# A change to a kernel

A Trainium2 kernel in raw Bass for eight cores. Each change is traced through the code before it is run; then its result is given, and at the end why.

## The inputs

From the reference program:

~~~python
D_MODEL = 4096
BATCH = 4
SEQ = 2048
DEPTH = 1
MIX_WIDTH = D_MODEL
HEAD_DIM = 128
CONV_WIDTH = MIX_WIDTH // 2
GMLP_WIDTH = MIX_WIDTH - CONV_WIDTH
CONV_GROUPS = CONV_WIDTH // HEAD_DIM
GMLP_HEADS = GMLP_WIDTH // HEAD_DIM
CONV_K = 3
CHUNK = 128
D_FF = 4 * D_MODEL
IN_PROJ_WIDTH = 3 * CONV_WIDTH + 2 * GMLP_WIDTH
EPS = 1e-5
kernel_name = "hybrid_shortconv_gmlp_block"
def setup_inputs(seed: int = 0) -> dict:
    key = jax.random.key(seed)
    ks = jax.random.split(key, 13)
    f32 = jnp.float32
    x = jax.random.normal(ks[0], (BATCH, SEQ, D_MODEL), f32)
    mix_norm_g = 1.0 + 0.02 * jax.random.normal(ks[1], (DEPTH, D_MODEL), f32)
    w_in = jax.random.normal(ks[2], (DEPTH, D_MODEL, IN_PROJ_WIDTH), f32) * D_MODEL ** -0.5
    conv_w = jax.random.normal(ks[3], (DEPTH, CONV_K, CONV_WIDTH), f32) * CONV_K ** -0.5
    spatial_w = jax.random.normal(ks[4], (DEPTH, GMLP_HEADS, CHUNK, CHUNK), f32) * (0.5 * CHUNK ** -0.5)
    spatial_b = 1.0 + 0.02 * jax.random.normal(ks[5], (DEPTH, GMLP_HEADS, CHUNK), f32)
    conv_out_norm_g = 1.0 + 0.02 * jax.random.normal(ks[6], (DEPTH, CONV_WIDTH), f32)
    gmlp_out_norm_g = 1.0 + 0.02 * jax.random.normal(ks[7], (DEPTH, GMLP_WIDTH), f32)
    w_out = jax.random.normal(ks[8], (DEPTH, MIX_WIDTH, D_MODEL), f32) * MIX_WIDTH ** -0.5
    mlp_norm_g = 1.0 + 0.02 * jax.random.normal(ks[9], (DEPTH, D_MODEL), f32)
    w_up = jax.random.normal(ks[10], (DEPTH, D_MODEL, D_FF), f32) * D_MODEL ** -0.5
    w_down = jax.random.normal(ks[11], (DEPTH, D_FF, D_MODEL), f32) * D_FF ** -0.5
    final_norm_g = 1.0 + 0.02 * jax.random.normal(ks[12], (D_MODEL,), f32)
    return {"x": x, "mix_norm_g": mix_norm_g, "w_in": w_in, "conv_w": conv_w,
            "spatial_w": spatial_w, "spatial_b": spatial_b,
            "conv_out_norm_g": conv_out_norm_g, "gmlp_out_norm_g": gmlp_out_norm_g,
            "w_out": w_out, "mlp_norm_g": mlp_norm_g, "w_up": w_up, "w_down": w_down,
            "final_norm_g": final_norm_g}
~~~

## The kernel

This version passes the check below. Parts that the changes do not touch are left out, as marked.

~~~python
import numpy as np
from contextlib import ExitStack
import concourse.bass as bass
import concourse.mybir as mybir
from concourse.bass_utils import run_bass_kernel_spmd
F32 = mybir.dt.float32
BF16 = mybir.dt.bfloat16
AF = mybir.ActivationFunctionType
ALU = mybir.AluOpType
AXX = mybir.AxisListType.X
D = 4096
TOK = 1024
NT = 8
KC = 32
CW = 2048
DFF = 16384
EPS = 1e-5
NP = DFF // 256
KN = 6
NK = 10
NPP = NP - KN * NK
NPL = 2 * NPP
NPAR = 112
NWARM = 44
XTW = TOK + 2
NQ = 2 * NK
LASTQ = 2 * NQ - 1
KBX = [(0, 4), (4, 8), (8, 16), (16, 24), (24, 32)]
XS = [(0, 4), (4, 8), (8, 12), (12, 14)]
UP_FIRST = (5, 2, 6, 1, 3, 4, 7)
UP_ORDER = (1, 6, 7, 5, 2, 3, 4)
OPS = (3, 5, 4, 2, 1, 6, 7)
ORDER = (0, 1, 4, 5, 2, 3, 6, 7)
class Steps:
    def __init__(self, nc, es, known):
        self.nc, self.es, self.known = nc, es, known
        self.sems, self.count, self.seen = {}, {}, {}
    def sem(self, name):
        if name not in self.sems:
            self.sems[name] = self.es.enter_context(self.nc.semaphore(name))
            self.count[name] = 0
        return self.sems[name]
    def one(self, name, *key, by=1):
        s = self.sem(name)
        self.count[name] += by
        assert (name, key) not in self.seen, (name, key)
        self.seen[name, key] = self.count[name]
        return s, by
    def dma(self, name, *key):
        return self.one(name, *key, by=16)
    def at(self, name, *key):
        s = self.sem(name)
        return s, self.known[name, key] if self.known else 1
# ... lines 54 to 60 left out
    def spatial(hd):
        return [(("s", hd, h), ("dve_in", "bias", hd, h)) for h in range(2)]
# ... lines 63 to 91 left out
        for half in (1, 0):
# ... lines 93 to 106 left out
        for half in range(2):
# ... lines 108 to 111 left out
GROUPS = psum_groups()
BANK = {k: i % 8 for i, (k, _) in enumerate(GROUPS)}
BANK_FREE = {GROUPS[i][0]: GROUPS[i - 8][1] for i in range(8, len(GROUPS))}
def build(known):
    nc = bass.Bass("TRN2", target_bir_lowering=False)
    dt_in = lambda n, s: nc.dram_tensor(n, s, F32, kind="ExternalInput").ap()
# ... lines 118 to 130 left out
    w_d = dt_in("w_d", [NK * 16, 128, KN * 512])
    w_pl = dt_in("w_pl", [8, 128, NPL * 512])
    out = nc.dram_tensor("out", [TOK, D], F32, kind="ExternalOutput").ap()
    h_d = nc.dram_tensor("h_d", [8, 128, 4096], F32).ap()
    hh_d = nc.dram_tensor("hh_d", [4, 128, 4096], F32).ap()
    a7_d = [[nc.dram_tensor("a7_d%d_%d" % (k, h), [128, 7 * KN * 256], BF16).ap() for h in range(2)]
            for k in range(NK)]
    m_d = [[nc.dram_tensor("m_d%d_%d" % (i, j), [128, 2048], F32).ap() for j in range(4)] for i in range(2)]
    al_d = nc.dram_tensor("al_d", [NPL, 128, TOK], BF16).ap()
    with ExitStack() as es:
        sb = lambda n, s, d: es.enter_context(nc.sbuf_tensor(n, s, d))
        st = Steps(nc, es, known)
        one, dma, at = st.one, st.dma, st.at
        AB_BYTES = 65536 + KC * XTW * 2
        T_BYTES = 46 * 1024
        AB = sb("AB", [128, AB_BYTES // 4], F32)
        TT = sb("TT", [128, T_BYTES // 4], F32)
        WS = sb("ws", [128, 8192], F32)
# ... lines 149 to 152 left out
        ps = [es.enter_context(nc.psum_tensor("ps%d" % i, [128, 512], F32)) for i in range(8)]
        def view(t, lo, n, dt=F32):
            ap = t[:, lo // 4:(lo + n * (4 if dt == F32 else 2) + 3) // 4]
            return ap if dt == F32 else ap.bitcast(dt)[:, 0:n]
        slots = [view(WS, i * 8192, 4096, BF16) for i in range(4)] + \
                [view(TT, 16384 + i * 8192, 4096, BF16) for i in range(2)]
        yT = view(AB, 0, 32768, BF16).rearrange("p (c t) -> p c t", t=TOK)
        XT = view(AB, 65536, KC * XTW, BF16).rearrange("p (c t) -> p c t", t=XTW)
        X2 = view(AB, 65536, 32768, BF16).rearrange("p (c t) -> p c t", t=TOK)
# ... lines 162 to 199 left out
        a21 = view(TT, 13312, 512, BF16)
        ah = [view(t_, lo, 7 * KN * 256, BF16) for t_, lo in ((TT, 11264), (AB, 12288))]
        ah3 = [a.rearrange("p (o i t) -> p o i t", i=KN, t=256) for a in ah]
        AH_CUT = [slice(0, 4 * KN * 256), slice(4 * KN * 256, 7 * KN * 256)]
        W_AT = [[(AB, lo) for lo in (0, 6144, 33792, 39936, 46080, 52224, 58368)],
                [(TT, 32768), (TT, 38912)] + [(WS, 6144 * i) for i in range(5)]]
        wdb = [[view(t_, lo, KN * 512, BF16) for t_, lo in W_AT[s]] for s in range(2)]
        wop = [{3: w[0], 5: w[1], 2: w[2], 4: w[3], 1: w[4], 6: w[5], 7: w[6]} for w in wdb]
        AL_AT = [[(WS, 2048 * i) for i in range(NPL)],
                 [(AB, lo) for lo in (58368, 60416, 62464, 8192, 10240)] + [(TT, 45056), (WS, 30720), (TT, 8192)]]
        al = [[view(t_, lo, TOK, BF16) for t_, lo in p] for p in AL_AT]
        PL_AT = [[(TT, 24576), (TT, 16384), (WS, 16384), (WS, 24576)],
                 [(AB, lo) for lo in (0, 33792, 41984, 50176)]]
        wpl = [[view(t_, lo, NPL * 512, BF16) for t_, lo in p] for p in PL_AT]
        mg = view(TT, 0, 2048)
        mgt = [mg[:, i * 512:(i + 1) * 512] for i in range(4)]
        hs = view(TT, 8192, 512)
        junk2 = view(AB, 64512, 512, BF16)
        gf1 = [view(TT, 45056, 512), view(WS, 30720, 512)]
        hu = [view(TT, 0, 1024), view(TT, 4096, 1024)]
        gf2 = view(TT, 11264, 2048)
        HH_AT = [(TT, 19456), (AB, 12288), (AB, 20480), (WS, 0), (WS, 8192), (WS, 16384), (TT, 32768)]
        hh = [view(t_, lo, 2048).rearrange("p (b c) -> p b c", c=512) for t_, lo in HH_AT]
        g1 = pcol[:, 0:32]
        ga = pcol[:, 32:48]
        gb = pcol[:, 48:64]
# ... lines 226 to 241 left out
        def slot_of(i):
            if i >= UP0:
                p = (i - UP0) // 2
                return (p % 3 if p < NP - 4 else p % 2) * 2 + i % 2
            return i % 4
        half_cols = lambda h: slice(h * 512, (h + 1) * 512)
        pcs = lambda p: slice(p * 342, (p + 1) * 342)
        def blk(Q):
            return Q // 2 if Q < NQ else 2 * NK - 1 - Q // 2
        def at_acc(b, t):
            return acc[:, b, t, :]
        def turn_done(db):
            return [at("turn%d" % t, db) for t in range(NT)]
        def acc_of(dl, m, tp):
            return {3: (2 * dl + 1, tp), 5: (2 * dl + 1, tp), 4: (2 * dl, tp + 4), 2: (2 * dl, tp + 4),
                    1: (2 * dl + 1, tp + 4), 6: (2 * dl + 1, tp + 4), 7: (2 * dl, tp)}[m]
        def mend_tiles(j):
            g, odd = j // 2, j % 2
            dl, tp = g // 4, g % 4
            return dl, tp, [(0, tp + 4, 1), (1, tp + 4, 3)] if odd else [(1, tp, 2), (0, tp, 0)]
        FQ = [(b, t0) for dl in range(2) for half in range(2) for t0 in (2 * half, 2 * half + 4)
              for b in (2 * dl, 2 * dl + 1)]
        def sync_program(e):
            for k in range(4):
                e.dma_start(out=xst[k], in_=xT[k]).then_inc(*dma("x%d" % k, k))
                e.dma_start(out=fst[1][:, half_cols(k)], in_=w_kq[0][:, half_cols(k)]).then_inc(*dma("w0a%d" % k))
            e.dma_start(out=fst[0], in_=w_kq[0][:, 2048:4096]).then_inc(*dma("w0b"))
            for k in (4, 5):
                e.dma_start(out=xst[k], in_=xT[k]).then_inc(*dma("x%d" % k, k))
            def bias_load(hd):
                e.dma_start(out=biasb[hd % 2], in_=sp_b[hd].partition_broadcast(128)).then_inc(
                    *dma("bias%d" % (hd % 2), hd))
# ... lines 274 to 279 left out
            def x_load(db):
                e.dma_start(out=xr[db % 2], in_=x[:, db * 512:(db + 1) * 512].rearrange(
                    "(t p) c -> p t c", p=128)).then_inc(*dma("xr%d" % (db % 2), db))
                e.dma_start(out=g2b[db % 2], in_=g2r[db * 512:(db + 1) * 512].partition_broadcast(128)).then_inc(
                    *dma("g2b%d" % (db % 2), db))
            def turn(db, t):
                e.wait_ge(*at("dve_out", "x2", db, t))
                e.dma_start_transpose(out=X2[:, db * 4:db * 4 + 4, t * 128:(t + 1) * 128], in_=x2t[t]).then_inc(
                    *dma("turn%d" % t, db))
# ... lines 289 to 292 left out
            for db in range(8):
# ... lines 294 to 300 left out
                e.wait_ge(*at("dve_out", "o", db, 0, 7))
                e.dma_start(out=h_d[db].rearrange("p (t c) -> p t c", c=512), in_=xr[db % 2]).then_inc(
                    *dma("h_store%d" % (db % 2), db))
            def store_plain(p):
                quad = {11: A7[1], 22: A7[2], 12: A7[5], 21: A7[6]} if p % 2 else \
                    {11: A7[3], 22: A7[4], 12: a12, 21: a21}
                e.wait_ge(*at("act_up", "q11", p))
                for i, (n, c, h) in enumerate(((11, 0, 0), (21, 0, 1), (12, 1, 0), (22, 1, 1))):
                    if p > 0:
                        e.wait_ge(*at("al_st%d" % i, p - 1))
                    e.dma_start(out=al_d[2 * p + c][:, half_cols(h)], in_=quad[n]).then_inc(*dma("al_st%d" % i, p))
            def store_seven(p):
                k, i = divmod(p - NPP, KN)
                e.wait_ge(*at("dve_up", "a7", p, 7))
                for h in range(2):
                    src = at7_last if p == NP - 1 else at7
                    e.dma_start(out=a7_d[k][h].rearrange("p (o i t) -> p o i t", i=KN, t=256)[:, :, i, :],
                                in_=src[:, :, h * 256:(h + 1) * 256]).then_inc(
                        *dma("a7_last%d" % h if p == NP - 1 else "a7_st%d" % h, p))
            def half_load(h, k, n):
                for c in range(2):
                    if n > 0:
                        e.wait_ge(*at("pe_dn", "m", n, h, (2, 7)[c], 1))
                    e.dma_start(out=ah[h][:, AH_CUT[c]], in_=a7_d[k][h][:, AH_CUT[c]]).then_inc(
                        *dma("ah%d" % (2 * h + c), n))
            for p in range(NP):
                if p == NP - 2:
# ... lines 328 to 330 left out
                    e.dma_start(out=view(WS, 0, NPL * 1024, BF16).rearrange("p (c t) -> p c t", t=TOK),
                                in_=al_d.rearrange("c p t -> p c t")).then_inc(*dma("al", 0))
                if p < NPP:
                    store_plain(p)
# ... lines 335 to 340 left out
            store_seven(NP - 1)
            e.wait_ge(*at("pe_dn", "p22", 0, 3))
            half_load(0, 0, 0)
            for h in range(2):
                e.wait_ge(*at("a7_last%d" % h, NP - 1))
            def hh_load(i):
                t = ORDER[i]
                e.dma_start(out=hh[i % 7], in_=hh_d[:, :, t * 512:(t + 1) * 512].rearrange("b p c -> p b c")).then_inc(
                    *dma("hh%d" % (i % 7), i))
            for Q in range(1, LASTQ - 1, 2):
                if Q != NQ - 1:
                    for h in range(2):
                        half_load(h, blk(Q + 1), Q)
            e.wait_ge(*at("pe_dn", "m", LASTQ - 1, 1, 7, 1))
            e.wait_ge(*at("dve_dn", "mend_g", 15, 1))
            for c in range(NPL):
                e.dma_start(out=al[1][c], in_=al_d[c]).then_inc(*dma("al", 1 + c))
            e.wait_ge(*at("pe_dn", "m", LASTQ, 0, 7, 1))
            e.dma_start(out=gf2, in_=fin_g[2048:4096].partition_broadcast(128)).then_inc(*dma("gf2"))
            for i in range(2):
                e.wait_ge(*at("hh_st%d" % i, 15))
            hh_load(0)
            e.wait_ge(*at("pe_dn", "m", LASTQ, 1, 7, 1))
            for i in range(1, 7):
                hh_load(i)
            def store(t, c0, src):
                w = src.shape[1] * src.shape[2]
                first = (t, c0) == (ORDER[0], 0)
                e.dma_start(out=out[t * 128:(t + 1) * 128, c0:c0 + w].rearrange("p (b c) -> p b c", c=512),
                            in_=src).then_inc(*dma("out_first" if first else "out", t, c0))
# ... lines 371 to 391 left out
        def pool_program(e):
            def w_load(i):
                e.dma_start(out=slots[slot_of(i)], in_=order[i]).then_inc(*dma("slot%d" % slot_of(i), i))
            def first_x(k):
                if k >= 8:
                    e.wait_ge(*at("act_in", "x_sq", k - 8))
                e.dma_start(out=xst[k % 8], in_=xT[k]).then_inc(*dma("xp%d" % (k % 8), k))
            def first_half(i):
                e.dma_start(out=slots[1][:, i * 2048:(i + 1) * 2048], in_=w_kq[1][:, i * 2048:(i + 1) * 2048]).then_inc(
                    *dma("w1%s" % "vu"[i]))
# ... lines 402 to 443 left out
            def pair_load(p):
                for f in range(2):
                    i = UP0 + 2 * p + f
                    old = p - 3 if p < NP - 2 else p - 2
                    if old == 0:
                        e.wait_ge(*at("pe_up", "up", 0, 7))
                    elif old > 0:
                        e.wait_ge(*at("pe_up", "up", old, (3, 4)[f]))
                    w_load(i)
            e.wait_ge(*at("h_store1", 7))
            e.wait_ge(*at("act_out", "sq", 7, 7))
            e.wait_ge(*at("dve_out", "x2", 7, 7))
            for p in range(2, NP - 2):
                pair_load(p)
            def plain_load(n, b):
                e.dma_start(out=wpl[n][b], in_=w_pl[4 * n + b]).then_inc(*dma("wpl%d" % b, n))
            e.wait_ge(*at("pe_up", "up", NP - 5, 4))
            plain_load(0, 1)
            plain_load(0, 0)
            pair_load(NP - 2)
            pair_load(NP - 1)
            def wd_load(Q):
                n, k, dl = Q // NQ, blk(Q), Q % 2
                for j in (0, 2, 1, 3):
                    if Q >= 2:
                        e.wait_ge(*at("pe_dn", "m", Q - 2, 1, (3, 5, 2, 4)[j], 1))
                    elif Q == 1 and j >= 2:
                        e.wait_ge(*at("pe_dn", "p22", 1, 3))
                    e.dma_start(out=wdb[Q % 2][j], in_=w_d[k * 16 + (2 * n + dl) * 4 + j]).then_inc(
                        *dma("wd%d_%d" % (Q % 2, j), Q))
            e.wait_ge(*at("pe_up", "up", NP - 1, 6))
            wd_load(0)
            e.wait_ge(*at("pe_up", "up", NP - 1, 4))
            plain_load(0, 3)
            plain_load(0, 2)
            def untangle(dl, half):
                for tp in (2 * half, 2 * half + 1):
                    e.wait_ge(*at("dve_dn", "acc", LASTQ - 1 + dl, half, 7, tp % 2))
                    t12, t21, t11, t22 = at_acc(2 * dl + 1, tp), at_acc(2 * dl, tp + 4), at_acc(2 * dl, tp), \
                        at_acc(2 * dl + 1, tp + 4)
                    e.tensor_tensor(out=t11, in0=t11, in1=t12, op=ALU.subtract).then_inc(*one("pool_dn", 11, dl, tp))
                    e.tensor_tensor(out=t21, in0=t21, in1=t12, op=ALU.subtract).then_inc(*one("pool_dn", 21, dl, tp))
                    e.wait_ge(*at("pool_dn", 21, dl, tp))
                    e.tensor_tensor(out=t22, in0=t22, in1=t21, op=ALU.subtract).then_inc(*one("pool_dn", 22, dl, tp))
            for Q in range(LASTQ):
                if Q % 2 == 0 and Q not in (0, NQ):
                    e.wait_ge(*at("ah1", Q - 1))
                wd_load(Q + 1)
            untangle(0, 0)
            e.wait_ge(*at("pe_dn", "m", LASTQ - 1, 1, 7, 1))
            for b in range(4):
                plain_load(1, b)
            untangle(0, 1)
            untangle(1, 0)
            untangle(1, 1)
            e.wait_ge(*at("gf2"))
            for t in ORDER:
                e.wait_ge(*at("act_dn", "last", t, 1))
# ... lines 502 to 504 left out
        def act_program(e):
# ... lines 506 to 518 left out
            def root(dst, src, width, bias, *key):
                e.activation(out=dst, in_=src, func=AF.Sqrt, scale=1.0 / width, bias=bias).then_inc(*one(*key))
            def u_gelu(hd, p):
                g = gu[hd % 4][:, half_cols(p)]
                e.wait_ge(*at("dve_in", "u", hd, p))
                e.activation(out=g, in_=g, func=AF.Gelu_apprx_tanh).then_inc(*one("act_in", "u", hd, p))
            def v_gelu(n, t, src):
                e.activation(out=gv[:, t, :], in_=src, func=AF.Gelu_apprx_tanh, scale=inv8[:, t:t + 1]).then_inc(
                    *one("act_in", "v", n, t))
            def spatial(hd):
                for h in range(2):
                    e.wait_ge(*at("dve_in", "gate", hd, h))
                    if hd > 0:
                        e.wait_ge(*at("dve_in", "ysq", hd - 1, h))
                    e.activation(out=sq[h], in_=tb[h], func=AF.Square).then_inc(*one("act_in", "ysq", hd, h))
                    e.activation(out=yT[:, 16 + hd, half_cols(h)], in_=tb[h], func=AF.Copy,
                                 scale=gb[:, hd:hd + 1]).then_inc(*one("act_in", "y", hd, h))
# ... lines 536 to 584 left out
            def copy(src, dst, *key):
                e.activation(out=dst, in_=src, func=AF.Copy).then_inc(*one("act_up", *key))
            def relu(src, dst, *key):
                e.activation(out=dst, in_=src, func=AF.Relu).then_inc(*one("act_up", *key))
            def square(src, dst, *key):
                e.activation(out=dst, in_=src, func=AF.Square).then_inc(*one("act_up", *key))
            def quads(p):
                if p < NPP and p % 2:
                    return {11: A7[1], 22: A7[2], 12: A7[5], 21: A7[6]}
                a = A7_LAST if p == NP - 1 else A7
                return {11: a[3], 22: a[4], 12: a12, 21: a21}
# ... lines 596 to 607 left out
            for p in range(1, NP):
                A, B, C = [ps[BANK[n, p]][:] for n in "ABC"]
# ... lines 610 to 645 left out
            def spill(dl, half):
                for tp in (2 * half, 2 * half + 1):
                    e.wait_ge(*at("dve_dn", "acc", NQ - 2 + dl, half, 7, tp % 2))
                    e.dma_start(out=m_d[dl][tp].rearrange("p (b t c) -> p b t c", b=2, c=512),
                                in_=acc[:, 2 * dl:2 * dl + 2, tp:tp + 5:4, :]).then_inc(*dma("md%d" % (4 * dl + tp)))
            def hs_load(j, n):
                dl, tp, tiles = mend_tiles(j)
                b, t = 2 * dl + tiles[n][0], tiles[n][1]
                if n or j:
                    e.wait_ge(*at("dve_dn", "mend_h", *((j, 0) if n else (j - 1, 1))))
                e.dma_start(out=hs, in_=h_d[b][:, t * 512:(t + 1) * 512]).then_inc(*dma("hs", j, n))
            def mend_load(j):
                dl, tp, tiles = mend_tiles(j)
                if j % 8 == 0:
                    for b in (2 * dl, 2 * dl + 1):
                        if j:
                            e.wait_ge(*at("dve_dn", "mend_g", j - 1, 1))
                        e.dma_start(out=gf1[b % 2], in_=fin_g[b * 512:(b + 1) * 512].partition_broadcast(128)).then_inc(
                            *dma("gf1_%d" % (b % 2), j))
                if j % 2 == 0:
                    for n in range(2):
                        if j > 0:
                            e.wait_ge(*at("hh_st%d" % n, j - 1))
                    e.wait_ge(*at("md%d" % (4 * dl + tp)))
                    e.dma_start(out=mg, in_=m_d[dl][tp]).then_inc(*dma("mg", j))
                hs_load(j, 0)
            def mend(j):
                dl, tp, tiles = mend_tiles(j)
                for n, (bo, t, i) in enumerate(tiles):
# ... lines 675 to 680 left out
                    if n == 0:
                        hs_load(j, 1)
                    e.wait_ge(*at("dve_dn", "mend_g", j, n))
                    e.dma_start(out=hh_d[b][:, t * 512:(t + 1) * 512], in_=mgt[i]).then_inc(*dma("hh_st%d" % n, j))
            def h_load(i):
                b, t0 = FQ[i]
                if i >= 2:
                    e.wait_ge(*at("dve_dn", "fold", i - 2, 1))
                e.dma_start(out=hu[i % 2], in_=h_d[4 + b][:, t0 * 512:(t0 + 2) * 512]).then_inc(*dma("hu%d" % (i % 2), i))
            for Q in (NQ - 2, NQ - 1):
                spill(Q % 2, 0)
                spill(Q % 2, 1)
            mend_load(0)
            for j in range(16):
                mend(j)
                if j < 15:
                    mend_load(j + 1)
            for n in range(2):
                e.wait_ge(*at("hh_st%d" % n, 15))
            for i in range(10):
                h_load(i)
            def finish(t):
                i = ORDER.index(t)
                e.wait_ge(*at("dve_dn", "inv", t))
                e.wait_ge(*at("hh%d" % (i % 7), i))
                e.activation(out=hh[i % 7], in_=hh[i % 7], func=AF.Copy, scale=fin8[:, t:t + 1]).then_inc(
                    *one("act_dn", "x", t))
                e.wait_ge(*at("pool_dn", "g", t))
                v = acc[:, 0:2, t, :]
                e.activation(out=v, in_=v, func=AF.Copy, scale=fin8[:, t:t + 1]).then_inc(*one("act_dn", "low", t))
            junk_free = ("act_dn", "mend", 15, 1)
            for i, (t, b) in enumerate([(t, b) for t in ORDER for b in range(4)]):
                if i in (0, 1, 4, 5, 8, 9):
                    h_load(10 + 2 * (i // 4) + i % 4)
                e.wait_ge(*at("dve_dn", "last", t, b))
                e.wait_ge(*at(*junk_free))
                junk_free = ("act_dn", "last", t, b)
                e.activation(out=junk2, in_=at_acc(b, t), func=AF.Square,
                             accum_out=statp[:, t * 8 + 4 + b:t * 8 + 5 + b]).then_inc(*one("act_dn", "last", t, b))
                u = ORDER[i // 4 - 1]
                if b == 1 and i > 4:
                    e.wait_ge(*at("dve_dn", "sum", u))
                    root(fin8[:, u:u + 1], fin8[:, u:u + 1], D, EPS, "act_dn", "root", u)
                if b == 2 and i > 4:
                    finish(u)
            t = NT - 1
# ... lines 727 to 736 left out
        def dve_program(e):
            def add(dst, a, b, key, op=ALU.add):
                e.tensor_tensor(out=dst, in0=a, in1=b, op=op).then_inc(*one(*key))
# ... lines 740 to 776 left out
            def u_scale(hd, p, src):
                e.tensor_tensor(out=gu[hd % 4][:, half_cols(p)], in0=src, in1=inv_bc[:, 2 + p * 512:514 + p * 512],
                                op=ALU.mult).then_inc(*one("dve_in", "u", hd, p))
            def u_piece(hd, p):
                e.wait_ge(*at("pe_in", "u", hd, p))
                if p == 0:
                    e.wait_ge(*at("dve_in", "gate", hd - 4, 1))
                u_scale(hd, p, ps[BANK["u", hd, p]][:])
# ... lines 785 to 862 left out
            def x2_scale(db, t):
                if db > 0:
                    e.wait_ge(*at("turn%d" % t, db - 1))
                e.scalar_tensor_tensor(out=x2t[t], in0=xr[db % 2][:, t, :], scalar=guard[:, t:t + 1], in1=g2b[db % 2],
                                       op0=ALU.mult, op1=ALU.mult).then_inc(*one("dve_out", "x2", db, t))
            def x_sum(n, i0, i1):
                r = slice(i0, i1)
                o, a, b, op = {1: (S1, x11, x22, ALU.add), 6: (S6, x11, x12, ALU.add), 7: (S7, x21, x22, ALU.add),
                               3: (x12, x12, x22, ALU.subtract), 4: (x21, x21, x11, ALU.subtract)}[n]
                e.tensor_tensor(out=o[:, r], in0=a[:, r], in1=b[:, r], op=op).then_inc(*one("dve_up", "x", n, i0))
            def w_sum(p, n):
                f0, f1 = [slots[slot_of(UP0 + 2 * p + f)] for f in range(2)]
                b11, b12, b21, b22 = f0[:, 0:2048], f0[:, 2048:4096], f1[:, 0:2048], f1[:, 2048:4096]
                s1, s2, s5 = wsum[p % 2]
                o, a, b, op = {5: (s5, b11, b12, ALU.add), 2: (s2, b21, b22, ALU.add), 1: (s1, b11, b22, ALU.add),
                               6: (b21, b21, b11, ALU.subtract), 7: (b12, b12, b22, ALU.subtract)}[n]
                e.tensor_tensor(out=o, in0=a, in1=b, op=op).then_inc(*one("dve_up", "w", p, n))
            def w_here(p):
                for i in (UP0 + 2 * p, UP0 + 2 * p + 1):
                    e.wait_ge(*at("slot%d" % slot_of(i), i))
            LAST_X = [((6, 0), (6, 1)), ((6, 2), (6, 3)), ((7, 0), (7, 1)), ((7, 2),), (), (), (), ()]
# ... lines 884 to 953 left out
            def mlp_scale():
                e.reduce_sum(out=tmp8, in_=statp[:].rearrange("p (t b) -> p t b", b=8), axis=AXX).then_inc(
                    *one("dve_up", "scale", 0))
                e.wait_ge(*at("dve_up", "scale", 0))
                e.tensor_scalar(out=tmp8, in0=tmp8, scalar1=1.0 / D, scalar2=EPS, op0=ALU.mult, op1=ALU.add).then_inc(
                    *one("dve_up", "scale", 1))
                for i in range(2):
                    e.wait_ge(*at("dve_up", "scale", 1 + i))
                    add(tmp8, tmp8, guard, ("dve_up", "scale", 2 + i), ALU.mult)
                e.wait_ge(*at("dve_up", "scale", 3))
                e.reciprocal(out=inv2m, in_=tmp8).then_inc(*one("dve_up", "inv2m"))
            M = {n: ps[BANK["up", 0, n]][:] for n in UP_FIRST}
# ... lines 966 to 1004 left out
            def next_sum(p, n):
                if p + 1 < NP:
                    if n == 1:
                        w_here(p + 1)
                    if n in (1, 2, 5):
                        e.wait_ge(*at("pe_up", "up", p - 1, n))
                    w_sum(p + 1, n)
            for p in range(1, NP):
                A, B, C, E = [ps[BANK[n, p]][:] for n in "ABCE"]
# ... lines 1014 to 1039 left out
            def wd_sum(Q, n):
                o = wop[Q % 2]
                r, a, b, op = {6: (6, 2, 3, ALU.add), 3: (3, 3, 5, ALU.subtract), 1: (1, 2, 5, ALU.add),
                               7: (7, 4, 5, ALU.add), 4: (4, 4, 2, ALU.subtract)}[n]
                if n == 6:
                    for j in range(4):
                        e.wait_ge(*at("wd%d_%d" % (Q % 2, j), Q))
                    if Q >= 2:
                        e.wait_ge(*at("pe_dn", "m", Q - 2, 1, 7, 1))
                add(o[r], o[a], o[b], ("dve_dn", "w", Q, n), op)
            def evict(dst, src, *key):
                e.tensor_copy(out=dst, in_=src).then_inc(*one(*key))
            for dl in range(2):
                for tp in range(4):
                    pa, pb = ps[BANK["pa", dl, tp]][:], ps[BANK["pb", dl, tp]][:]
                    t12 = at_acc(2 * dl + 1, tp)
                    e.wait_ge(*at("pe_dn", "p12", dl, tp))
                    evict(t12, pa, "dve_dn", "p12", dl, tp)
                    e.wait_ge(*at("pe_dn", "p21", dl, tp))
                    e.wait_ge(*at("dve_dn", "p12", dl, tp))
                    add(at_acc(2 * dl, tp + 4), pb, t12, ("dve_dn", "p21", dl, tp))
                    e.wait_ge(*at("pe_dn", "p11", dl, tp))
                    evict(at_acc(2 * dl, tp), pa, "dve_dn", "p11", dl, tp)
                    e.wait_ge(*at("pe_dn", "p22", dl, tp))
                    evict(at_acc(2 * dl + 1, tp + 4), pb, "dve_dn", "p22", dl, tp)
                    if (dl, tp) == (0, 0):
                        sevens(NP - 1)
                    if dl == 1:
                        for m in ((6,), (3,), (1, 7), (4,))[tp]:
                            wd_sum(0, m)
            def h_add(v, t, c, *key):
                e.scalar_tensor_tensor(out=v, in0=v, scalar=inv2m[:, t:t + 1], in1=c, op0=ALU.mult,
                                       op1=ALU.add).then_inc(*one("dve_dn", *key))
            def mend_step(j, r):
                dl, tp, tiles = mend_tiles(j)
                subs = [(3, 1)] if j % 2 else [(0, 2), (1, 2)]
                if r in (1, 2) and r <= len(subs):
                    a, b = subs[r - 1]
                    if j % 2 == 0:
                        e.wait_ge(*at("mg", j))
                    add(mgt[a], mgt[a], mgt[b], ("dve_dn", "mend_s", j, r - 1), ALU.subtract)
                if r in (3, 10):
                    n = 0 if r == 3 else 1
                    bo, t, i = tiles[n]
                    e.wait_ge(*at("hs", j, n))
                    e.wait_ge(*at("dve_dn", "mend_s", j, len(subs) - 1))
                    h_add(mgt[i], t, hs, "mend_h", j, n)
                if r in (5, 12):
                    n = 0 if r == 5 else 1
                    bo, t, i = tiles[n]
                    e.wait_ge(*at("act_dn", "mend", j, n))
                    e.wait_ge(*at("gf1_%d" % bo, j // 8 * 8))
                    add(mgt[i], mgt[i], gf1[bo], ("dve_dn", "mend_g", j, n), ALU.mult)
            def fold(i, x):
                b, t0 = FQ[i]
                e.wait_ge(*at("pool_dn", 22, b // 2, t0 % 4 + x))
                if x == 0:
                    e.wait_ge(*at("hu%d" % (i % 2), i))
                h_add(at_acc(b, t0 + x), t0 + x, hu[i % 2][:, x * 512:(x + 1) * 512], "fold", i, x)
            unit = ("dve_dn", "p22", 1, 3)
            for Q in range(2 * NQ):
                dl = Q % 2
                sums = dict(zip((1, 4, 7, 9, 11) if dl else (5, 7, 9, 11, 13), (6, 3, 1, 7, 4)))
                for half in range(2):
                    folds = dict(zip((4, 5, 7, 8, 10, 11, 12, 13), [(4 * half + i, x) for i in range(4) for x in range(2)]))
                    e.wait_ge(*at(*unit))
                    unit = ("dve_dn", "acc", Q, half, 7, 1)
                    for r, (m, x) in enumerate([(m, x) for m in OPS for x in range(2)]):
                        tp = 2 * half + x
                        v = at_acc(*acc_of(dl, m, tp))
                        bank = ps[BANK["w" if m in (5, 2, 6) else "z", Q, half, x]][:]
                        e.wait_ge(*at("pe_dn", "m", Q, half, m, x))
                        if Q // 2 == NK and m == 3:
                            e.wait_ge(*at("md%d" % (4 * dl + tp)))
                        if m in (5, 2, 6):
                            e.wait_ge(*at("dve_dn", "acc", Q, half, {5: 3, 2: 4, 6: 1}[m], x))
                        if Q // 2 == NK and m in (3, 4, 1, 7):
                            evict(v, bank, "dve_dn", "acc", Q, half, m, x)
                        else:
                            add(v, bank, v, ("dve_dn", "acc", Q, half, m, x))
                        if half == 1 and Q < LASTQ and r in sums:
                            wd_sum(Q + 1, sums[r])
                        if half == 0 and 0 <= Q - NQ - 2 < 16:
                            mend_step(Q - NQ - 2, r)
                        if Q == LASTQ and r in folds:
                            fold(*folds[r])
            def inverse(t):
                e.wait_ge(*at("act_dn", "root", t))
                e.reciprocal(out=fin8[:, t:t + 1], in_=fin8[:, t:t + 1]).then_inc(*one("dve_dn", "inv", t))
            def both(t):
                v = acc[:, 2:4, t, :]
                e.wait_ge(*at("dve_dn", "inv", t))
                e.wait_ge(*at("gf2"))
                e.scalar_tensor_tensor(out=v, in0=v, scalar=fin8[:, t:t + 1],
                                       in1=gf2[:, 1024:2048].rearrange("p (b c) -> p b c", c=512), op0=ALU.mult,
                                       op1=ALU.mult).then_inc(*one("dve_dn", "both", t))
            for i, (t, b) in enumerate([(t, b) for t in ORDER for b in range(4)]):
                if i in (0, 1, 4, 5, 8, 9, 12, 13):
                    f = 8 + 2 * (i // 4) + i % 4
                    fold(f, 0)
                    fold(f, 1)
                v = at_acc(b, t)
                e.wait_ge(*at("pe_dn", "last", t, b))
                if b == 0:
                    e.wait_ge(*at("dve_dn", "fold", 7, 1))
                if b >= 2:
                    e.wait_ge(*at("dve_dn", "fold", 8 + i // 8 * 2 + b - 2, 1))
                e.scalar_tensor_tensor(out=v, in0=ps[BANK["last", t, b]][:], scalar=inv2m[:, t:t + 1], in1=v,
                                       op0=ALU.mult, op1=ALU.add).then_inc(*one("dve_dn", "last", t, b))
                if (t, b) == (NT - 1, 3):
                    e.wait_ge(*at("act_dn", "last", t, 2))
                    e.reduce_sum(out=tmp8[:, 0:1], in_=statp[:, t * 8:t * 8 + 7], axis=AXX).then_inc(
                        *one("dve_dn", "rest0"))
# ... lines 1153 to 1155 left out
                u = ORDER[i // 4 - 1]
                if b == 1 and i > 4:
                    e.wait_ge(*at("act_dn", "last", u, 3))
                    e.reduce_sum(out=fin8[:, u:u + 1], in_=statp[:, u * 8:u * 8 + 8], axis=AXX).then_inc(
                        *one("dve_dn", "sum", u))
                if b == 2 and i > 4:
                    inverse(u)
                    both(u)
# ... lines 1164 to 1170 left out
        def pe_program(e):
            def begin(*key):
                if key in BANK_FREE:
                    e.wait_ge(*at(*BANK_FREE[key]))
                return ps[BANK[key]]
# ... lines 1176 to 1179 left out
            def run(bank, pairs, name, *key, first=True, last=True, again=False):
                for i, (l, r) in enumerate(pairs):
                    mm = e.matmul(bank, lhsT=l, rhs=r, start=first and i == 0, stop=last and i == len(pairs) - 1,
                                  skip_group_check=again)
                mm.then_inc(*one(name, *key))
            def slot_here(i):
                e.wait_ge(*at("slot%d" % slot_of(i), i))
                return slots[slot_of(i)]
            for q, (k0, k1) in enumerate(KBX):
# ... lines 1189 to 1212 left out
                for i in range(8):
                    hd, p = i // 2, i % 2
                    run(begin("u0", q, i)[:], [(sl[:, off + k * 512 + hd * 128:off + k * 512 + hd * 128 + 128],
                                                XT[:, k0 + k, 2 + p * 512:514 + p * 512]) for k in range(n)],
                        "pe_in", "u0", q, i)
            def in_piece(slot, lo, n, name, *key):
                run(begin(*key)[:, 0:n], [(slot[:, kc * 128:(kc + 1) * 128], XT[:, kc, lo:lo + n]) for kc in range(KC)],
                    name, *key)
            def sums(bank, *key):
                for t in range(NT):
                    mm = e.matmul(bank[:, t:t + 1], lhsT=sqacc[:, t * 128:(t + 1) * 128], rhs=ones_f[:, 0:1],
                                  start=True, stop=True)
                mm.then_inc(*one(*key))
            def spatial(hd):
                for h in range(2):
                    bank = begin("s", hd, h)
                    if hd == 0:
                        e.wait_ge(*at("pool_in"))
                    if h == 0:
                        e.wait_ge(*at("act_in", "v", hd // 4, 7))
                    for ck in range(4):
                        c = h * 4 + ck
                        mm = e.matmul(bank[:, ck * 128:ck * 128 + 128], lhsT=gv[:, c, hd % 4 * 128:hd % 4 * 128 + 128],
                                      rhs=wm3[:, hd, :], start=True, stop=True)
                    mm.then_inc(*one("pe_in", "s", hd, h))
# ... lines 1238 to 1290 left out
            def w_of(p, n):
                f0, f1 = [slots[slot_of(UP0 + 2 * p + f)] for f in range(2)]
                return {1: wsum[p % 2][0], 2: wsum[p % 2][1], 5: wsum[p % 2][2], 3: f0[:, 0:2048], 7: f0[:, 2048:4096],
                        6: f1[:, 0:2048], 4: f1[:, 2048:4096]}[n]
            def product(p, n, bank, i0=0, i1=16, first=True, last=True, again=False):
                w = w_of(p, n)
                for i in range(i0, i1):
                    mm = e.matmul(bank[:], lhsT=w[:, i * 128:(i + 1) * 128], rhs=xop[n][:, i], start=first and i == i0,
                                  stop=last and i == i1 - 1, skip_group_check=again)
                return mm
# ... lines 1301 to 1319 left out
            for p in range(1, NP):
                A, B, C, E = [ps[BANK[n, p]] for n in "ABCE"]
# ... lines 1322 to 1336 left out
            def plain(n, b, t, bank, first, *key):
                w = wpl[n][b]
                run(bank[:], [(a[:, t * 128:(t + 1) * 128], w[:, c * 512:(c + 1) * 512]) for c, a in enumerate(al[n])],
                    "pe_dn", *key, first=first, again=not first)
            e.wait_ge(*at("al", 0))
            for dl in range(2):
                for b in (2 * dl + 1, 2 * dl):
                    e.wait_ge(*at("wpl%d" % b, 0))
                for tp in range(4):
                    pa, pb = begin("pa", dl, tp), ps[BANK["pb", dl, tp]]
# ... lines 1347 to 1353 left out
            def loaded(Q):
                k = Q // 2
                if k == 0:
                    return 0
                return NQ - 3 if k == NK else 2 * k - 1
            for Q in range(2 * NQ):
                for half in range(2):
                    for m in OPS:
# ... lines 1362 to 1367 left out
                        for x in range(2):
# ... lines 1369 to 1371 left out
                                bank = ps[BANK[kind, Q, half, x]]
                                e.wait_ge(*at("dve_dn", "acc", Q, half, {4: 3, 2: 5, 1: 4, 6: 2, 7: 1}[m], x))
                            w = wop[Q % 2][m]
                            run(bank[:], [(ah3[half][:, OPS.index(m), i, x * 128:(x + 1) * 128],
                                           w[:, i * 512:(i + 1) * 512]) for i in range(KN)],
                                "pe_dn", "m", Q, half, m, x, first=m in (3, 5, 6), again=m not in (3, 5, 6))
            e.wait_ge(*at("al", NPL))
            for b in range(4):
                e.wait_ge(*at("wpl%d" % b, 1))
            for t in ORDER:
                for b in range(4):
                    plain(1, b, t, begin("last", t, b), True, "last", t, b)
        with nc.Block() as block:
            block.sync(sync_program)
            block.gpsimd(pool_program)
# ... lines 1387 to 1390 left out
def build_nc():
    return build(build(None)[1])[0]
# ... lines 1393 to 1447 left out
~~~

## The check

Each version is built for the chip and then run in the instruction-level simulator with its race detector on. The run must end, and the outputs must be finite and agree with the reference within bounds. A version can fail by a data race, a semaphore race, a deadlock, NaN or inf, wrong values, a read of memory that it has not written, or a refusal by the build. The simulator fills memory that was never written with NaN and refuses most reads of bytes that still belong to an earlier tile.

## Change 1, to the kernel above

~~~diff
--- before.py
+++ after.py
@@ -137,6 +137,7 @@
             for k in range(NK)]
     m_d = [[nc.dram_tensor("m_d%d_%d" % (i, j), [128, 2048], F32).ap() for j in range(4)] for i in range(2)]
     al_d = nc.dram_tensor("al_d", [NPL, 128, TOK], BF16).ap()
+    wpl_d = nc.dram_tensor("wpl_d", [8, 128, NPL * 512], BF16).ap()
     with ExitStack() as es:
         sb = lambda n, s, d: es.enter_context(nc.sbuf_tensor(n, s, d))
         st = Steps(nc, es, known)
@@ -216,7 +217,7 @@
         hs = view(TT, 8192, 512)
         junk2 = view(AB, 64512, 512, BF16)
         gf1 = [view(TT, 45056, 512), view(WS, 30720, 512)]
-        hu = [view(TT, 0, 1024), view(TT, 4096, 1024)]
+        hu = [view(t_, lo, 1024) for t_, lo in ((TT, 0), (TT, 4096), (TT, 27648), (AB, 28672), (WS, 24576), (TT, 40960))]
         gf2 = view(TT, 11264, 2048)
         HH_AT = [(TT, 19456), (AB, 12288), (AB, 20480), (WS, 0), (WS, 8192), (WS, 16384), (TT, 32768)]
         hh = [view(t_, lo, 2048).rearrange("p (b c) -> p b c", c=512) for t_, lo in HH_AT]
@@ -261,6 +262,9 @@
             return dl, tp, [(0, tp + 4, 1), (1, tp + 4, 3)] if odd else [(1, tp, 2), (0, tp, 0)]
         FQ = [(b, t0) for dl in range(2) for half in range(2) for t0 in (2 * half, 2 * half + 4)
               for b in (2 * dl, 2 * dl + 1)]
+        H_SEQ = (0, 1, 2, 3, 8, 4, 5, 9, 10, 11, 12, 13, 6, 7, 14, 15)
+        H_BUF = dict(zip(H_SEQ, (0, 1, 0, 1, 2, 0, 1, 5, 3, 4, 2, 0, 1, 5, 3, 4)))
+        H_OLD = {2: 0, 3: 1, 4: 2, 5: 3, 12: 8, 13: 4, 6: 5, 7: 9, 14: 10, 15: 11}
         def sync_program(e):
             for k in range(4):
                 e.dma_start(out=xst[k], in_=xT[k]).then_inc(*dma("x%d" % k, k))
@@ -351,10 +355,27 @@
                 if Q != NQ - 1:
                     for h in range(2):
                         half_load(h, blk(Q + 1), Q)
+            def al_load(c):
+                e.dma_start(out=al[1][c], in_=al_d[c]).then_inc(*dma("al", 1 + c))
+            def plain_load(b):
+                e.dma_start(out=wpl[1][b], in_=wpl_d[4 + b]).then_inc(*dma("wpm%d" % b))
+            e.wait_ge(*at("dve_dn", "mend_g", 15, 1))
+            e.wait_ge(*at("plc", 7))
+            for c in (5, 6, 7):
+                al_load(c)
+            e.wait_ge(*at("pe_dn", "m", LASTQ - 1, 1, 5, 1))
+            plain_load(0)
+            al_load(3)
+            al_load(4)
+            e.wait_ge(*at("pe_dn", "m", LASTQ - 1, 1, 2, 1))
+            plain_load(1)
+            e.wait_ge(*at("pe_dn", "m", LASTQ - 1, 1, 1, 1))
+            plain_load(2)
+            e.wait_ge(*at("pe_dn", "m", LASTQ - 1, 1, 6, 1))
+            plain_load(3)
             e.wait_ge(*at("pe_dn", "m", LASTQ - 1, 1, 7, 1))
-            e.wait_ge(*at("dve_dn", "mend_g", 15, 1))
-            for c in range(NPL):
-                e.dma_start(out=al[1][c], in_=al_d[c]).then_inc(*dma("al", 1 + c))
+            for c in (0, 1, 2):
+                al_load(c)
             e.wait_ge(*at("pe_dn", "m", LASTQ, 0, 7, 1))
             e.dma_start(out=gf2, in_=fin_g[2048:4096].partition_broadcast(128)).then_inc(*dma("gf2"))
             for i in range(2):
@@ -455,11 +476,15 @@
             e.wait_ge(*at("dve_out", "x2", 7, 7))
             for p in range(2, NP - 2):
                 pair_load(p)
-            def plain_load(n, b):
-                e.dma_start(out=wpl[n][b], in_=w_pl[4 * n + b]).then_inc(*dma("wpl%d" % b, n))
+                if p % 4 == 0 and p // 4 in range(3, 11):
+                    i = p // 4 - 3
+                    e.dma_start(out=wpl_d[i], in_=w_pl[i]).then_inc(*dma("plc", i))
+            def plain_load(b):
+                e.dma_start(out=wpl[0][b], in_=wpl_d[b]).then_inc(*dma("wpl%d" % b, 0))
+            e.wait_ge(*at("plc", 7))
             e.wait_ge(*at("pe_up", "up", NP - 5, 4))
-            plain_load(0, 1)
-            plain_load(0, 0)
+            plain_load(1)
+            plain_load(0)
             pair_load(NP - 2)
             pair_load(NP - 1)
             def wd_load(Q):
@@ -474,8 +499,8 @@
             e.wait_ge(*at("pe_up", "up", NP - 1, 6))
             wd_load(0)
             e.wait_ge(*at("pe_up", "up", NP - 1, 4))
-            plain_load(0, 3)
-            plain_load(0, 2)
+            plain_load(3)
+            plain_load(2)
             def untangle(dl, half):
                 for tp in (2 * half, 2 * half + 1):
                     e.wait_ge(*at("dve_dn", "acc", LASTQ - 1 + dl, half, 7, tp % 2))
@@ -490,9 +515,6 @@
                     e.wait_ge(*at("ah1", Q - 1))
                 wd_load(Q + 1)
             untangle(0, 0)
-            e.wait_ge(*at("pe_dn", "m", LASTQ - 1, 1, 7, 1))
-            for b in range(4):
-                plain_load(1, b)
             untangle(0, 1)
             untangle(1, 0)
             untangle(1, 1)
@@ -684,9 +706,10 @@
                     e.dma_start(out=hh_d[b][:, t * 512:(t + 1) * 512], in_=mgt[i]).then_inc(*dma("hh_st%d" % n, j))
             def h_load(i):
                 b, t0 = FQ[i]
-                if i >= 2:
-                    e.wait_ge(*at("dve_dn", "fold", i - 2, 1))
-                e.dma_start(out=hu[i % 2], in_=h_d[4 + b][:, t0 * 512:(t0 + 2) * 512]).then_inc(*dma("hu%d" % (i % 2), i))
+                if i in H_OLD:
+                    e.wait_ge(*at("dve_dn", "fold", H_OLD[i], 1))
+                e.dma_start(out=hu[H_BUF[i]], in_=h_d[4 + b][:, t0 * 512:(t0 + 2) * 512]).then_inc(
+                    *dma("hu%d" % H_BUF[i], i))
             for Q in (NQ - 2, NQ - 1):
                 spill(Q % 2, 0)
                 spill(Q % 2, 1)
@@ -697,7 +720,15 @@
                     mend_load(j + 1)
             for n in range(2):
                 e.wait_ge(*at("hh_st%d" % n, 15))
-            for i in range(10):
+            for i in H_SEQ[:4]:
+                h_load(i)
+            e.wait_ge(*at("pe_dn", "m", LASTQ, 0, 7, 1))
+            for i in H_SEQ[4:7]:
+                h_load(i)
+            e.wait_ge(*at("pe_dn", "m", LASTQ, 1, 5, 1))
+            h_load(9)
+            e.wait_ge(*at("pe_dn", "m", LASTQ, 1, 7, 1))
+            for i in (10, 11, 12):
                 h_load(i)
             def finish(t):
                 i = ORDER.index(t)
@@ -710,8 +741,8 @@
                 e.activation(out=v, in_=v, func=AF.Copy, scale=fin8[:, t:t + 1]).then_inc(*one("act_dn", "low", t))
             junk_free = ("act_dn", "mend", 15, 1)
             for i, (t, b) in enumerate([(t, b) for t in ORDER for b in range(4)]):
-                if i in (0, 1, 4, 5, 8, 9):
-                    h_load(10 + 2 * (i // 4) + i % 4)
+                for f in {4: (7,), 8: (13, 6), 12: (14, 15)}.get(i, ()):
+                    h_load(f)
                 e.wait_ge(*at("dve_dn", "last", t, b))
                 e.wait_ge(*at(*junk_free))
                 junk_free = ("act_dn", "last", t, b)
@@ -1094,14 +1125,15 @@
                 b, t0 = FQ[i]
                 e.wait_ge(*at("pool_dn", 22, b // 2, t0 % 4 + x))
                 if x == 0:
-                    e.wait_ge(*at("hu%d" % (i % 2), i))
-                h_add(at_acc(b, t0 + x), t0 + x, hu[i % 2][:, x * 512:(x + 1) * 512], "fold", i, x)
+                    e.wait_ge(*at("hu%d" % H_BUF[i], i))
+                h_add(at_acc(b, t0 + x), t0 + x, hu[H_BUF[i]][:, x * 512:(x + 1) * 512], "fold", i, x)
             unit = ("dve_dn", "p22", 1, 3)
             for Q in range(2 * NQ):
                 dl = Q % 2
                 sums = dict(zip((1, 4, 7, 9, 11) if dl else (5, 7, 9, 11, 13), (6, 3, 1, 7, 4)))
                 for half in range(2):
-                    folds = dict(zip((4, 5, 7, 8, 10, 11, 12, 13), [(4 * half + i, x) for i in range(4) for x in range(2)]))
+                    folds = {11: (8, 0), 12: (8, 1), 2: (2, 0), 3: (2, 1), 6: (3, 0), 7: (3, 1)} if half else \
+                        {3: (0, 0), 4: (0, 1), 6: (1, 0), 7: (1, 1)}
                     e.wait_ge(*at(*unit))
                     unit = ("dve_dn", "acc", Q, half, 7, 1)
                     for r, (m, x) in enumerate([(m, x) for m in OPS for x in range(2)]):
@@ -1123,6 +1155,8 @@
                             mend_step(Q - NQ - 2, r)
                         if Q == LASTQ and r in folds:
                             fold(*folds[r])
+            LAST_FOLDS = {3: (9,), 6: (4,), 7: (5,), 10: (10,), 11: (11,), 14: (12,), 16: (13,), 20: (6,), 22: (7,),
+                          24: (14,), 26: (15,)}
             def inverse(t):
                 e.wait_ge(*at("act_dn", "root", t))
                 e.reciprocal(out=fin8[:, t:t + 1], in_=fin8[:, t:t + 1]).then_inc(*one("dve_dn", "inv", t))
@@ -1134,16 +1168,12 @@
                                        in1=gf2[:, 1024:2048].rearrange("p (b c) -> p b c", c=512), op0=ALU.mult,
                                        op1=ALU.mult).then_inc(*one("dve_dn", "both", t))
             for i, (t, b) in enumerate([(t, b) for t in ORDER for b in range(4)]):
-                if i in (0, 1, 4, 5, 8, 9, 12, 13):
-                    f = 8 + 2 * (i // 4) + i % 4
+                for f in LAST_FOLDS.get(i, ()):
                     fold(f, 0)
                     fold(f, 1)
                 v = at_acc(b, t)
                 e.wait_ge(*at("pe_dn", "last", t, b))
-                if b == 0:
-                    e.wait_ge(*at("dve_dn", "fold", 7, 1))
-                if b >= 2:
-                    e.wait_ge(*at("dve_dn", "fold", 8 + i // 8 * 2 + b - 2, 1))
+                e.wait_ge(*at("dve_dn", "fold", FQ.index((b, t // 2 * 2)), 1))
                 e.scalar_tensor_tensor(out=v, in0=ps[BANK["last", t, b]][:], scalar=inv2m[:, t:t + 1], in1=v,
                                        op0=ALU.mult, op1=ALU.add).then_inc(*one("dve_dn", "last", t, b))
                 if (t, b) == (NT - 1, 3):
@@ -1375,9 +1405,9 @@
                             run(bank[:], [(ah3[half][:, OPS.index(m), i, x * 128:(x + 1) * 128],
                                            w[:, i * 512:(i + 1) * 512]) for i in range(KN)],
                                 "pe_dn", "m", Q, half, m, x, first=m in (3, 5, 6), again=m not in (3, 5, 6))
-            e.wait_ge(*at("al", NPL))
+            e.wait_ge(*at("al", 3))
             for b in range(4):
-                e.wait_ge(*at("wpl%d" % b, 1))
+                e.wait_ge(*at("wpm%d" % b))
             for t in ORDER:
                 for b in range(4):
                     plain(1, b, t, begin("last", t, b), True, "last", t, b)
~~~

### Trace

1. Hunks in order.
 - `wpl_d`: a new bf16 DRAM scratch tensor, [8, 128, 4096].
 - `hu`: grows from two to six buffers of 4096 bytes, in TT, AB and WS.
 - `H_SEQ`, `H_BUF`, `H_OLD`: load order up to load 12, buffer, and the older fold that frees it.
 - Sync: `al[1]` and `wpl[1]` loads split behind separate PE waits; new semaphores `wpm0..3`; a wait on `plc`.
 - Pool: eight DRAM-to-DRAM casts into `wpl_d`; `wpl[0]` now read from there; the four `wpl[1]` loads and their wait removed.
 - Act: `h_load` reordered, on `hu0..hu5`.
 - DVE: new `folds`, new `LAST_FOLDS`, new fold wait in the last loop.
 - PE: waits on `("al", 3)` and `wpm`.

2. Who writes `wpl_d`? NP = 64, KN*NK = 60, so NPP = 4 and NPL = 8; each row has 4096 elements. The loop runs p = 2..61, and `p % 4 == 0` with p // 4 in 3..10 gives p = 12, 16, ..., 40, so i = 0..7. All eight rows are written. The source is F32 and the destination BF16, issued by Pool; the Trainium skill's DMA page puts casts on SWDGE only, so the engine is legal. `plc` reaches 8*16 = 128 and both readers wait on `at("plc", 7)`, the full count. The same page warns that DMAs in flight together on one semaphore can fill each other's counts, so that a partial count does not show which of them has landed; no partial count is used here. The later loads are bf16 to bf16, so sync may issue those for `wpl[1]`.

3. `wpl[0]` keeps its order and PE waits: b = 1, 0 after `up, NP-5, 4`, and 3, 2 after `up, NP-1, 4`. Its keys `("wpl%d", 0)` still exist. No key `("wpl%d", 1)` is left to be read, since PE now reads `wpm`.

4. Does the `al` count still mean all nine loads? Issue order is key 0, then c = 5, 6, 7, 3, 4, 0, 1, 2, giving 16, then 32, 48, 64, 80, 96, 112, 128, 144. Key 3 is c = 2, the last one, at 144. PE waits for 144. The early wait of 16 is met only by key 0, because sync issues the others after `mend_g 15`, far behind that PE wait. This count is exact.

5. Early `al` loads. c = 5 writes TT 45056..47104 (`gf1[0]`), c = 6 writes WS 30720..32768 (`gf1[1]`), c = 7 writes TT 8192..10240 (`hs`). The final DVE reads of these are mend steps of j = 15, and `mend_g 15, 1` is the last of them. `wdb[1]` ends at TT 45056 and WS 30720, so it does not touch them. All mend steps fall at Q = 22..37, so the wait is reachable.

6. `wpl[1]` against `wdb[0]` at Q = LASTQ-1 = 38. A `wdb` piece is 6144 bytes and OPS is 3, 5, 4, 2, 1, 6, 7.
 - `plain_load(0)`: AB 0..8192 lies in pieces for m3 (0) and m5 (6144). It waits on half 1, m5, x = 1. Loads c = 3, 4 at AB 8192..12288 lie in the m5 piece, and `ah[1]` starts at 12288.
 - `plain_load(1)`: 33792..41984 covers m2 (33792) and part of m4 (39936). The wait is on m2, which comes after m4.
 - `plain_load(2)`: 41984..50176 covers m4 and m1 (46080). The wait is on m1.
 - `plain_load(3)`: 50176..58368 covers m1 and m6 (52224). The wait is on m6.
 - c = 0..2: 58368..64512 is the m7 piece. The wait is on m7.
 PE matmuls complete in program order, so each wait covers the earlier products.

7. Could DVE's `wd_sum(38)` still be reading those pieces? It runs in Q = 37. PE at Q = 38, half 0, m4 waits on `acc, 38, 0, 3`, a later value of the same `dve_dn`. Half 1 follows, so the DVE reads are ordered before the sync loads. `wd_load(39)` writes `wdb[1]`, elsewhere.

8. New `hu` bytes.
 - hu2, TT 27648..31744, lies in `ah[0]` (11264..32768). Load 8 waits for `LASTQ, 0, 7, 1`, its last reader. hh slot 0 ends at 27648.
 - hu5, TT 40960..45056, lies in `wdb[1]`'s m5 piece (38912..45056). Load 9 waits for `LASTQ, 1, 5, 1`; the DVE sums that read this piece are ordered by the chain of step 7 one Q later. hh slot 6 ends at 40960.
 - hu3, AB 28672..32768, lies in `ah[1]`; hu4, WS 24576..28672, lies in the m7 piece. Loads 10 and 11 wait for `LASTQ, 1, 7, 1`. hh slots 2 and 5 end exactly at 28672 and 24576.
 - hu0 and hu1 cover `mg`, behind both `hh_st` waits at j = 15.

9. Buffer reuse. Issue order is 0, 1, 2, 3, 8, 4, 5, 9, 10, 11, 12, then 7, 13, 6, 14, 15. hu0 holds 0, 2, 4, 13; hu1 holds 1, 3, 5, 6; hu2 holds 8, 12; hu5 holds 9, 7; hu3 holds 10, 14; hu4 holds 11, 15. `H_OLD` names each predecessor: 2:0, 4:2, 13:4, 3:1, 5:3, 6:5, 12:8, 7:9, 14:10, 15:11. Each waits on x = 1 of that fold, so no two loads share a buffer or its semaphore in flight.

10. Are the folds complete and ready? FQ is 0..3 = (0,0), (1,0), (0,4), (1,4); 4..7 the same at t0 = 2, 6; 8..15 for b = 2, 3. LASTQ does 0, 1 in half 0 and 2, 3, 8 in half 1; `LAST_FOLDS` does 9, 4, 5, 10, 11, 12, 13, 6, 7, 14, 15. All sixteen appear once. Fold 8 writes block 2, t = 0, 1, while LASTQ half 1 updates t = 2, 3, 6, 7; its `pool_dn 22` wait needs `untangle(1, 0)`, which needs only half 0.

11. The new wait `FQ.index((b, t // 2 * 2))` must follow an emitted fold. t = 0 needs 0, 1, 8, 9, and 9 comes at i = 3. t = 4 needs 10 and 11 at i = 10, 11, emitted there. t = 2 (i = 16..19) needs 4, 5, 12, 13, emitted at 6, 7, 14, 16. t = 6 (i = 24..27) needs 6, 7, 14, 15, emitted at 20, 22, 24, 26. No forward wait.

12. Is there a cycle between Act and DVE? Act loads 4 and 5 after folds 2 and 3; those need loads 2 and 3, already issued after folds 0 and 1 of half 0. Load 8 precedes load 4, and fold 8 comes at r = 11. Load 12 waits on fold 8, inside LASTQ. In the last loop Act i = 4 needs fold 9 (DVE i = 3), i = 8 needs folds 4 and 5 (i = 6, 7), i = 12 needs 10 and 11. DVE needs load 13 at i = 16, 6 at 20, 7 at 22, 14 at 24, each issued by Act by i = 12. `finish` and `root` look one token tile back. Pool's removed wait guarded only the removed loads; `untangle` has its own `acc` waits. No cycle closes.

13. Parts of `sync_program`, `pool_program`, `mend` and `psum_groups` are left out; no address of theirs decides a step above. Nine semaphores are added; the full total cannot be formed. SBUF allocation does not grow.

14. No fault was found. The riskiest new access is load 9 into hu5 while LASTQ half 1 still runs; `e.wait_ge(*at("pe_dn", "m", LASTQ, 1, 5, 1))` closes it. The DRAM-to-DRAM cast is the remaining unproven point, though its engine is legal. The forecast is a pass.

Verdict before the run: it passes the check (chance of passing: 90 in 100).

### Result

The version passed the check. It also gave the right result on a Trainium2 chip.

## Why change 1 passed

A near version failed with a semaphore race:

~~~text
SemaphoreRace: PE (I-27293) waits for semaphore $141 al >= 64, which can be met by SP (I-642) (incremented it to 32), SP (I-643) (incremented it to 48), SP (I-644) (incremented it to 64) and also by SP (I-656) (incremented it to 112), SP (I-657) (incremented it to 128), SP (I-658) (incremented it to 144): on hardware the wait may pass after either.
~~~

From that version to this one:

~~~diff
--- before.py
+++ after.py
@@ -1406,5 +1406,5 @@
                                            w[:, i * 512:(i + 1) * 512]) for i in range(KN)],
                                 "pe_dn", "m", Q, half, m, x, first=m in (3, 5, 6), again=m not in (3, 5, 6))
-            e.wait_ge(*at("al", NPL))
+            e.wait_ge(*at("al", 3))
             for b in range(4):
                 e.wait_ge(*at("wpm%d" % b))
~~~

The easiest place to break was the PE wait on `al`. All nine loads raise one semaphore by 16 each, and sync now issues `al[1]` in the order c = 5, 6, 7, 3, 4, 0, 1, 2. The key of load c is `1 + c`, so c = 7, key 8 = `NPL`, is only the fourth increment and stands at 64. The last is c = 2, key 3, at 144.

The near version still had `e.wait_ge(*at("al", NPL))`, so PE waited for 64. The message shows exactly that: `al >= 64` can be met by the increments to 32, 48 and 64 and also by those to 112, 128 and 144. Three later loads may land first and fill the count while c = 5, 6 or 7 has not landed. The DMA page of the Trainium skill gives the rule: DMAs in flight on one semaphore can fill each other's counts. Here, with these loads unordered among themselves, only the total covering all nine shows that the data is there.

`e.wait_ge(*at("al", 3))` waits for 144, all nine loads, which no subset can reach. The earlier wait, `at("al", 0)`, asks for 16; c = 5, 6, 7 are issued only after `mend_g 15`, which follows that wait through the PE products.

The trace in hindsight. The forecast was right. Step 4 decided it: it recounted the issue order, found key 3 at 144 as the last increment, and showed that the wait covers all nine loads. The near version's message confirms its 32, 48 and 64 for c = 5, 6, 7.

Step 13 is right in "Nine semaphores are added": `plc`, `wpm0` to `wpm3` and `hu2` to `hu5` are nine new names, and `hu0` and `hu1` are old. The pass settles the doubt of step 14 about the DRAM-to-DRAM cast, in the simulator and by the reported chip run. The "No cycle closes" of step 12 also covers left-out lines, such as the ends of the Act and DVE programs, which the change does not touch.

To carry over. When loads that share one DMA semaphore are reordered, check that the value of the key a reader waits on still counts every load, except those ordered after the wait or after the increments that the wait counts.
